# A change to a kernel

A Trainium2 kernel in raw Bass. Each change is traced through the code before it is run; then its result is given, and at the end why.

## The inputs

From the reference program:

~~~python
D_MODEL = 1024
BATCH = 1
SEQ = 256
DEPTH = 2
N_MIXERS = 2
N_A_LAYERS = (DEPTH + 1) // 2
N_B_LAYERS = DEPTH // 2
EPS = 1e-6
D_FF = ((8 * D_MODEL // 3 + 127) // 128) * 128
A_DK = 128
A_DV = 128
A_HEADS = D_MODEL // A_DK
A_CONV = 4
A_CHUNK = 64
B_HD = 64
B_HEADS = D_MODEL // B_HD
B_KV_HEADS = 4
B_WINDOW = 128
B_BLOCK = 128
DEPTH_2 = 1
N_META = 16
CHUNK = 128
META_PAD = (-N_META) % CHUNK
RET_HEADS = 8
RET_DK = 64
RET_DV = 128
RET_QK_W = RET_HEADS * RET_DK
RET_V_W = RET_HEADS * RET_DV
MLA_HEADS = 8
MLA_Q_RANK = 384
MLA_KV_RANK = 256
MLA_NOPE = 64
MLA_ROPE = 32
MLA_DV = 64
MLA_QK = MLA_NOPE + MLA_ROPE
D_FF_2 = ((-(-8 * D_MODEL // 3) + 255) // 256) * 256
ROPE_BASE = 10000.0
RMS_EPS = 1e-6
GN_EPS = 1e-5
SPLIT_SIZES = (RET_QK_W, RET_QK_W, RET_V_W, RET_V_W, MLA_Q_RANK, MLA_KV_RANK, MLA_ROPE, D_MODEL, D_MODEL)
SPLIT_IDX = tuple(int(s) for s in np.cumsum(SPLIT_SIZES)[:-1])
D_IN = int(sum(SPLIT_SIZES))
_drawn_inputs = setup_inputs
def setup_inputs(seed=0):
    out = dict(first_inputs(seed))
    for name, value in second_inputs(seed + 1).items():
        if name != "x":
            out[name + "_2"] = value
    return out
def setup_inputs(seed=0):
    import zlib
    import numpy as np
    out = dict(_drawn_inputs(seed))
    spreads = {}
    factors = {'ffn1_norm': 3.349,
     'ffn2_norm': 4.405,
     'a_out_norm': 4.481,
     'b_sinks': 2.785,
     'norm_mix_w_2': 3.897,
     'ret_gn_w_2': 8.0,
     'mla_q_norm_w_2': 8.0,
     'mla_kv_norm_w_2': 8.0,
     'norm_ffn_w_2': 13.318,
     'b_b_in': 4.777,
     'b_b_out': 4.677}
    for name, (base, spread) in spreads.items():
        noise = np.random.default_rng([zlib.crc32(name.encode()), seed]).standard_normal(out[name].shape)
        drawn = base * np.exp(spread * noise) if base else spread * noise
        out[name] = __import__('jax').numpy.asarray(drawn.astype(out[name].dtype))
    for name, factor in factors.items():
        out[name] = (out[name] * factor).astype(out[name].dtype)
    return out
~~~

## The kernel

This version passes the check below. Parts that the changes do not touch are left out, as marked.

~~~python
from contextlib import ExitStack
import numpy as np
import concourse.bass as bass
from concourse import mybir
F32 = mybir.dt.float32
R32 = mybir.dt.float32r
ALU = mybir.AluOpType
ACT = mybir.ActivationFunctionType
AX = mybir.AxisListType
P = 128
D = 1024
KB = D // P
SEQ = 256
META = 16
TOK = SEQ + META
FF = 2816
HB = FF // P
UNITS = HB // 2
EPS = 1e-6
SLOTS = 4
WIDE = 256
# ... lines 22 to 42 left out
FFN_SPLIT = [6, 6, 5, 5]
# ... lines 44 to 81 left out
VEC_ROWS, VEC_N = {}, 0
# ... lines 83 to 86 left out
    VEC_ROWS[_name] = VEC_N
    VEC_N += _n
CONV_N = 4 * A_QKV // P
NORM_OF = {"F0": "ffn1_norm_0", "A": "mix_norm_0", "F1": "ffn2_norm_0", "F2": "ffn1_norm_1", "B": "mix_norm_1",
# ... lines 91 to 133 left out
def build(nc, dram, out, stages=STAGES):
    ctx = ExitStack()
    with ctx:
        sem_of = {}
        def sem(name):
            if name not in sem_of:
                sem_of[name] = ctx.enter_context(nc.semaphore(name))
            return sem_of[name]
# ... lines 142 to 146 left out
        def place(name, shape, dt=F32, at=None):
            size = 4 * int(np.prod(shape[1:]))
            off = cursor[0] if at is None else at
            if at is None:
                cursor[0] = off + (size + 31) // 32 * 32
            assert off + size <= arena_bytes, (name, off, size)
            top[0] = max(top[0], off + size)
            return nc.alloc_sbuf_tensor_at(name, list(shape), dt, offset=ARENA0 + off)
        BT = 4 * TOK
        raw = place("raw", [P, SLOTS, KB * WIDE])
        whi = place("whi", [P, SLOTS, KB * WIDE], R32)
        wlo = place("wlo", [P, SLOTS, KB * WIDE], R32)
        x = place("x", [P, KB, TOK])
        u_at = cursor[0]
# ... lines 161 to 163 left out
        h2 = place("h2", [P, HB, 2, TOK], R32)
        hhi, hlo = h2[:, :, 0, :], h2[:, :, 1, :]
        std = place("std", [P, TOK])
        rstd = place("rstd", [P, TOK])
        scr_at = cursor[0]
        sq = place("sq", [P, KB, TOK])
        gate_s = place("gate_s", [P, 2, TOK])
# ... lines 171 to 174 left out
        vec = place("vec", [P, VEC_N])
        conv = place("conv", [P, CONV_N])
        eps_t = place("eps_t", [P, 32])
        w_both = eps_t[:, 16:16 + KB]
        kept = {n: place(n, [P, P]) for n in KEPT}
        ident, ones, meanw = kept["ident"], kept["ones"], kept["meanw"]
        m_at = cursor[0]
        ps = ctx.enter_context(nc.psum_tensor("ps", [P, 8, 512], F32))
        slots, first_slot = [], {}
        for st in stages:
            first_slot[st] = len(slots)
            slots += STAGE_SLOTS[st]()
        w_landed = [sem(f"w_landed{i}") for i in range(SLOTS)]
        w_hi = sem("w_hi")
        w_lo = sem("w_lo")
        w_used = sem("w_used")
        PARTS = 4
        MORE = PARTS
        l_half = sem("l_half")
# ... lines 194 to 198 left out
        def load_slot(sp, g, i=None, per=0, dcol=0):
            name, k0, nk, c0, wide = slots[g]
            s = g % SLOTS
            if g == 0 and not per:
                src = dram[name].rearrange("(k p) n -> p k n", p=P)
                for j in range(PARTS):
                    dst = raw[:, 0, part(j)].rearrange("p (k n) -> p k n", k=2)
                    sp.dma_start(dst, src[:, 2 * j:2 * j + 2, bass.ds(c0, wide)]).then_inc(w_landed[j], 16)
                return
            if g < SLOTS and not per:
                sp.wait_ge(w_landed[s], 16)
            if g >= SLOTS or per:
                sp.wait_ge(w_lo, MORE + g - SLOTS + 1 + (per * i if per else 0))
# ... lines 212 to 214 left out
            if g == 1 and not per:
                sp.dma_start(dst[:, 0:nk // 2], src[:, 0:nk // 2]).then_inc(l_half, 16)
                src, dst = src[:, nk // 2:nk], dst[:, nk // 2:nk]
            sp.dma_start(dst, src).then_inc(w_landed[s], 16)
        def round_slot(act, g, i=None, per=0, n=None):
            s, n = g % SLOTS, n or elems(g)
            step = per * i if per else 0
            act.wait_ge(w_landed[s], 16 * (g // SLOTS + (2 if s else 1)) + (16 * (per // SLOTS) * i if per else 0))
            if g >= SLOTS:
                act.wait_ge(w_used, g - SLOTS + 1 + step)
            nc.scalar.activation(whi[:, s, 0:n], raw[:, s, 0:n], ACT.Copy).then_inc(w_hi, 1)
        def rest_slot(dve, g, i=None, per=0, n=None, half=None):
            s, n = g % SLOTS, n or elems(g)
            dve.wait_ge(w_hi, MORE + g + 1 + (per * i if per else 0))
            c = slice(0, n) if half is None else slice(half * n // 2, (half + 1) * n // 2)
            ins = nc.vector.tensor_tensor(wlo[:, s, c], raw[:, s, c], whi[:, s, c].bitcast(F32), ALU.subtract)
            if half != 0:
                ins.then_inc(w_lo, 1)
        class Ahead:
            def __init__(self, eng, split):
                self.eng, self.split, self.done, self.half = eng, split, 0, 0
            def step(self, g):
                if self.done < min(g, len(slots)):
                    self.split(self.eng, self.done, half=self.half)
                    self.done, self.half = self.done + self.half, 1 - self.half
            def to(self, g):
                if self.half:
                    self.step(g)
                while self.done < min(g, len(slots)):
# ... lines 244 to 250 stand in the diff
            c = 0
            for b, o in enumerate(outs):
                m = widths[b] if widths else P
                for k in range(nk):
                    if ready and b == 0 and k % ready[2] == 0:
                        pe.wait_ge(ready[0], ready[1] + k // ready[2] + 1)
# ... lines 257 to 262 stand in the diff
                    hi, lo = rhs[0][:, k_first + k, tok], rhs[1][:, k_first + k, tok]
                    nc.tensor.matmul(o, whi[:, s, w], hi, start=(first and k == 0), stop=False)
                    nc.tensor.matmul(o, whi[:, s, w], lo, start=False, stop=False)
                    ins = nc.tensor.matmul(o, wlo[:, s, w], hi, start=False, stop=(last and k == nk - 1))
                c += m
                if block_done is not None and b == 0:
                    ins.then_inc(block_done, 1)
            ins.then_inc(w_used, 1)
        norm_no = {}
        for st in list(stages) + ["end"]:
            norm_no[st] = len(norm_no)
        tok_of = {st: slice(0, TOK) if st == "R" else slice(META, TOK) for st in STAGES}
        tok_of["end"] = slice(META, TOK)
        QT = slice(META, TOK)
        Q_TILES = [(META, P), (META + P, P)]
        s_x = sem("s_x")
        s_uhi = sem("s_uhi")
        s_ulo = sem("s_ulo")
        s_sq = sem("s_sq")
        s_sq2 = sem("s_sq2")
        s_both = sem("s_both")
        s_fold = sem("s_fold")
        s_sum = sem("s_sum")
        s_std = sem("s_std")
        s_rstd = sem("s_rstd")
        SUM_BANK = 7
        no_split = ("N", "end")
        in_two = ("F0", "A", "B", "N", "R", "end")
        def sums_to(st, through=False):
            return sum(2 if q in in_two else 1 for q in norm_no if norm_no[q] < norm_no[st] + through)
        def folds_to(st):
            return sum(3 if q in in_two else 4 for q in norm_no if norm_no[q] < norm_no[st])
# ... lines 295 to 299 left out
        def scaled_high(act, st, c):
            tok, w0 = tok_of[st], VEC_ROWS[NORM_OF[st if st in NORM_OF else "end"]]
            act.wait_ge(s_x, 4 * norm_no[st] + c + 1)
# ... lines 303 to 307 left out
        def sq_count(st):
            return 4 * (norm_no[st] - (norm_no[st] > norm_no["R"]))
        def squares_of(st):
            return sq2 if st == "R" else sq
        def only_squares(act, st, c):
            tok, n = tok_of[st], 4 * norm_no[st] + c
            if n >= 4:
                act.wait_ge(s_sum, sums_to(st))
            nc.scalar.activation(sq[:, 2 * c:2 * c + 2, tok], x[:, 2 * c:2 * c + 2, tok], ACT.Square).then_inc(s_sq, 1)
        def low_part(dve, st, c):
            tok, w0 = tok_of[st], VEC_ROWS[NORM_OF[st]]
# ... lines 319 to 324 left out
        def fold_squares(pool, st):
            tok, n, sq = tok_of[st], folds_to(st), squares_of(st)
            pairs = (1, 2) if st in in_two else (1, 2, 3)
            for i, c in enumerate(pairs):
                if st == "R":
                    pool.wait_ge(s_sq2, c + 1)
                else:
                    pool.wait_ge(s_sq, sq_count(st) + c + 1)
                if i:
                    pool.wait_ge(s_fold, n + i)
                nc.gpsimd.tensor_tensor(sq[:, 0:2, tok], sq[:, 0:2, tok], sq[:, 2 * c:2 * c + 2, tok],
                                        ALU.add).then_inc(s_fold, 1)
            pool.wait_ge(s_fold, n + len(pairs))
            nc.gpsimd.tensor_tensor(sq[:, 0, tok], sq[:, 0, tok], sq[:, 1, tok], ALU.add).then_inc(s_fold, 1)
        def add_squares(pe, st, last):
            tok, n, sq, two = tok_of[st], folds_to(st), squares_of(st), st in in_two
            bank = SUM_BANK - (st == "R")
            if last:
                if st == "R":
                    pe.wait_ge(s_sq2, 4)
                else:
                    pe.wait_ge(s_sq, sq_count(st) + 4)
            else:
                pe.wait_ge(s_fold, n + (3 if two else 4))
            for k in (6, 7) if last else (0,):
                ins = nc.tensor.matmul(ps[:, bank, tok], ones[:, :], sq[:, k, tok], start=not last, stop=(k == 7 or not two))
            ins.then_inc(s_sum, 1)
# ... lines 352 to 371 left out
        def stage_opening(pe, st, first, second, between=None):
# ... lines 373 to 393 left out
            pe.wait_ge(s_x, 4 * norm_no["N" if st == "R" else st] + 4)
# ... lines 395 to 400 left out
        def sums(pe, st):
            add_squares(pe, st, False)
            if st in in_two:
                add_squares(pe, st, True)
        def root(act, st):
            tok = tok_of[st]
            act.wait_ge(s_sum, sums_to(st, True))
            if norm_no[st]:
                act.wait_ge(s_rstd, norm_no[st])
            nc.scalar.activation(std[:, tok], ps[:, SUM_BANK, tok], ACT.Sqrt, scale=1.0 / D,
                                 bias=eps_t[:, 0:1]).then_inc(s_std, 1)
        def reciprocal_root(dve, st):
            tok = tok_of[st]
            dve.wait_ge(s_std, norm_no[st] + 1)
            nc.vector.reciprocal(rstd[:, tok], std[:, tok]).then_inc(s_rstd, 1)
        def over_pair(ap, shape):
            return ap.unsqueeze(1).broadcast_to(shape)
# ... lines 418 to 424 stand in the diff
        s_add = sem("s_add")
        s_low = sem("s_low")
        s_hid = sem("s_hid")
        s_hhi = sem("s_hhi")
        s_h = sem("s_h")
        ffn_no = {}
        for st in stages:
            if st[0] == "F":
                ffn_no[st] = len(ffn_no)
        def halves(bank):
            return ps[:, bank, :].rearrange("p (a t) -> p a t", a=2)
        def glu_banks(u):
            return 4 * (u % 2)
        def glu_products(pe, st, u, i=None, between=None):
            g, tok, b0 = first_slot[st] + 2 * u, tok_of[st], glu_banks(u)
            per = 4 if i is not None else 0
            if u >= 1 or i is not None:
                pe.wait_ge(s_up, UNITS * ffn_no[st] + u + (2 * i if i is not None else 0))
# ... lines 443 to 447 left out
        def glu_silu(act, st, u, i=None):
            n, k, k4 = UNITS * ffn_no[st] + u, (2 * i if i is not None else 0), (4 * i if i is not None else 0)
            g, tok, b0 = first_slot[st] + 2 * u, tok_of[st], glu_banks(u)
# ... lines 451 to 453 left out
            nc.scalar.activation(gate_s[:, :, tok], ps[:, b0:b0 + 2, SEQ:], ACT.Copy).then_inc(s_low, 1)
# ... lines 455 to 457 left out
            nc.scalar.activation(gate_a[:, :, tok], gate_s[:, :, tok], ACT.Silu).then_inc(s_act, 1)
            act.wait_ge(w_used, g + 2 + k4)
            nc.scalar.activation(up_s[:, :, tok], ps[:, b0 + 2:b0 + 4, SEQ:], ACT.Copy).then_inc(s_low, 1)
        def glu_hidden(dve, st, u, i=None):
            tok, b0 = tok_of[st], glu_banks(u)
# ... lines 463 to 465 left out
            add = (2 * UNITS + 4) * ffn_no[st] + 2 * u + 2 * k
            dve.wait_ge(s_low, 2 * (n + k) + 1)
            nc.vector.tensor_tensor(gate_s[:, :, tok], ps[:, b0:b0 + 2, 0:SEQ], gate_s[:, :, tok], ALU.add).then_inc(s_add, 1)
            dve.wait_ge(s_add, add + 1)
            nc.vector.tensor_tensor(gate_s[:, :, tok], gate_s[:, :, tok], r, ALU.mult).then_inc(s_gate, 1)
            dve.wait_ge(s_low, 2 * (n + k) + 2)
            nc.vector.tensor_tensor(up_s[:, :, tok], ps[:, b0 + 2:b0 + 4, 0:SEQ], up_s[:, :, tok], ALU.add).then_inc(s_up, 1)
            dve.wait_ge(s_up, n + 2 + k)
            nc.vector.tensor_tensor(up_s[:, :, tok], up_s[:, :, tok], r, ALU.mult).then_inc(s_add, 1)
            dve.wait_ge(s_add, add + 2)
# ... lines 476 to 481 left out
            nc.vector.tensor_tensor(hlo[:, blocks, tok], hid[:, :, tok], hhi[:, blocks, tok].bitcast(F32),
                                    ALU.subtract).then_inc(s_h, 1)
        def out_g0(st, n_pair):
            return first_slot[st] + len(STAGE_SLOTS[st]()) - 4 * n_pair
        def out_banks(c, st=None):
            if st == "A":
                return (4, 0, 4, 2)[c]
            return (5, 2)[c % 2] if st == "B" else 4 - 2 * (c % 2)
        def split_by(st, n_pair, c):
            return out_g0(st, n_pair) + (n_pair * (c + 1) + 2 if n_pair > 1 else 4 if c < 2 else 6)
        def out_update(dve, st, nxt, c, n_pair, scale):
            g, tok, b0 = out_g0(st, n_pair) + n_pair * c, QT, out_banks(c, st)
            if st != "F4" or c < 3:
                dve.wait_ge(w_used, g + n_pair)
            if st == "B":
                for b in range(2):
                    k = 2 * c + b
                    w = VEC_ROWS["b_b_out"] + k
                    ins = nc.vector.scalar_tensor_tensor(x[:, k, tok], ps[:, b0 + b, tok], vec[:, w:w + 1],
                                                         x[:, k, tok], ALU.add, ALU.add)
                ins.then_inc(s_x, 1)
                return
# ... lines 504 to 518 stand in the diff
                dve.wait_ge(s_add, (2 * UNITS + 4) * ffn_no[st] + 2 * UNITS + c + 1)
                nc.vector.scalar_tensor_tensor(xs, ps[:, b0:b0 + 2, 0:SEQ], scale, xs, ALU.mult, ALU.add).then_inc(s_x, 1)
                return
            nc.vector.scalar_tensor_tensor(xs, ps[:, b0:b0 + 2, tok], scale, xs, ALU.mult, ALU.add).then_inc(s_x, 1)
        def next_of(st):
            n = list(stages) + ["end"]
            return n[n.index(st) + 1]
        def ffn_load(sp, st):
            g0 = first_slot[st]
            for g in range(g0, g0 + 2 if g0 >= SLOTS else g0 + 6):
                load_slot(sp, g)
            lo = 0 if g0 >= SLOTS else 1
            with sp.Fori(lo, UNITS // 2) as i:
                for j in range(4):
                    load_slot(sp, g0 + 2 + j, i, per=4, dcol=2 * WIDE)
            with sp.Fori(0, 2) as i:
                for j in range(8):
                    load_slot(sp, g0 + 2 * UNITS + j, i, per=8, dcol=2 * WIDE)
        def ffn_act(act, st, ahead):
            g0, nxt = first_slot[st], next_of(st)
# ... lines 539 to 548 left out
        def both_squares(act, c):
            w0 = VEC_ROWS[NORM_OF["N"]]
            act.wait_ge(s_x, 4 * norm_no["N"] + c + 1)
# ... lines 552 to 558 left out
            for k in (2 * c, 2 * c + 1):
                ins = nc.scalar.activation(sq2[:, k, QT], x[:, k, QT], ACT.Square, scale=vec[:, w0 + k:w0 + k + 1])
# ... lines 561 to 566 left out
            ins.then_inc(s_ulo, 1)
        def meta_split(dve):
            f, r = [VEC_ROWS[NORM_OF[st]] for st in ("N", "R")]
            nc.vector.tensor_tensor(w_both, vec[:, f:f + KB], vec[:, r:r + KB], ALU.mult).then_inc(s_both, 1)
            t, hi, lo = sq2[:, :, 0:META], uhi[:, :, 0:META], ulo[:, :, 0:META]
            w = vec[:, r:r + KB].unsqueeze(2).broadcast_to([P, KB, META])
            nc.vector.tensor_tensor(t, x[:, :, 0:META], w, ALU.mult).then_inc(s_both, 1)
            dve.wait_ge(s_both, 2)
            nc.vector.tensor_copy(hi, t).then_inc(s_both, 1)
            dve.wait_ge(s_both, 3)
            nc.vector.tensor_tensor(lo, t, hi.bitcast(F32), ALU.subtract).then_inc(s_both, 1)
# ... lines 578 to 587 stand in the diff
                ins = nc.scalar.activation(y[:, k, QT], x[:, k, QT], ACT.Copy, scale=vec[:, w0 + k:w0 + k + 1])
            ins.then_inc(s_yw, 1)
        def out_act(act, st, nxt, n_pair, ahead):
            for c in range(4):
                ahead.to(split_by(st, n_pair, c))
                if nxt == "end":
                    end_squares(act, c)
                elif nxt == "N":
                    both_squares(act, c)
                else:
                    squares(act, nxt, c)
        def ffn_dve(dve, st, ahead):
            g0, nxt = first_slot[st], next_of(st)
            ahead.to(g0 + 4)
            reciprocal_root(dve, st)
            dve.wait_ge(s_rstd, norm_no[st] + 1)
            glu_hidden(dve, st, 0)
            with dve.Fori(0, UNITS // 2) as i:
# ... lines 606 to 613 left out
        def out_dve(dve, st, nxt, n_pair, scale, ahead):
            for c in range(4):
                if st not in ("B", "R"):
                    ahead.to(split_by(st, n_pair, c))
                out_update(dve, st, nxt, c, n_pair, scale)
                ahead.to(split_by(st, n_pair, c))
                if nxt == "N":
                    low_of_both(dve, c)
                elif nxt not in no_split:
                    low_part(dve, nxt, c)
        def ffn_pe(pe, st):
            g0, tok, nxt = first_slot[st], tok_of[st], next_of(st)
            if st == stages[0]:
                first_blocks(pe)
                sums(pe, st)
            else:
                rest = stage_opening(pe, st, (g0, [halves(b) for b in range(2)]), (g0 + 1, [halves(2 + b) for b in range(2)]))
                rest().then_inc(w_used, 1)
                sums(pe, st)
            with pe.Fori(0, UNITS // 2) as i:
                glu_products(pe, st, 1, i, between=lambda: pe.wait_ge(s_std, norm_no[st] + 1))
# ... lines 635 to 640 stand in the diff
                    k, b0 = 0, out_banks(c)
# ... lines 642 to 649 stand in the diff
            for c in range(4):
                if c >= 2:
                    pe.wait_ge(s_x, 4 * norm_no[nxt] + c - 1)
                k, b0 = 0, out_banks(c)
                for m, n in enumerate(splits):
                    slot_blocks(pe, g0 + len(splits) * c + m, [ps[:, b0 + b, tok] for b in range(2)], rhs, tok=tok,
                                k_first=k, first=(m == 0), last=(m == len(splits) - 1), ready=ready if c == 0 else None)
                    k += n
        y = place("y", [P, KB, TOK], at=scr_at + KB * BT)
        warm = place("warm", [P, 512], at=h_at + 40 * BT)
        std1 = place("std1", [P, TOK], at=h_at + 33 * BT)
# ... lines 661 to 667 stand in the diff
            for c in range(4):
                act.dma_start(x[:, 2 * c:2 * c + 2, :], dram["x"][:, 2 * c:2 * c + 2, :]).then_inc(l_x[c], 16)
        def other_loads(pool):
            for c in range(4):
                pool.wait_ge(l_x[c], 16)
                nc.gpsimd.memset(eps_t[:, 4 + c:5 + c], 0.0).then_inc(s_x, 1)
            for name in KEPT:
                pool.dma_start(kept[name][:, :], dram[name]).then_inc(l_ones, 16)
            pool.dma_start(conv[:, :], dram["vectors"][:, VEC_N:]).then_inc(la_tab, 16)
        def first_pe(pe):
            pe.wait_ge(s_up, 1)
            for i in range(3):
                nc.tensor.matmul(ps[:, 6, :], warm[:, 0:P], warm[:, :], start=True, stop=True)
        def first_dve(dve, ahead):
            nc.vector.memset(eps_t[:, 0:1], EPS)
            nc.vector.memset(eps_t[:, 1:2], GN_EPS)
            nc.vector.memset(eps_t[:, 2:3], 1.0)
# ... lines 685 to 691 left out
            for c in range(2):
                h = slice(c * HALF, (c + 1) * HALF)
                dve.wait_ge(w_hi, PARTS + c + 1)
                nc.vector.tensor_tensor(wlo[:, 1, h], raw[:, 1, h], whi[:, 1, h].bitcast(F32), ALU.subtract).then_inc(w_lo, 1)
            ahead.done = 2
        def first_act(act, ahead):
# ... lines 698 to 700 left out
            for c in range(PARTS):
                act.wait_ge(w_landed[c], 16)
                nc.scalar.activation(whi[:, 0, part(c)], raw[:, 0, part(c)], ACT.Copy).then_inc(w_hi, 1)
                scaled_high(act, stages[0], c)
            for c in range(2):
# ... lines 706 to 710 left out
                nc.scalar.activation(whi[:, 1, h], raw[:, 1, h], ACT.Copy).then_inc(w_hi, 1)
# ... lines 712 to 714 left out
        def both_roots_act(act):
            act.wait_ge(s_both, 6)
            nc.scalar.activation(std[:, :], std[:, :], ACT.Sqrt).then_inc(s_std, 1)
            nc.scalar.activation(std1[:, QT], ps[:, SUM_BANK, QT], ACT.Sqrt, scale=1.0 / D, bias=eps_t[:, 0:1]).then_inc(s_std, 1)
        def both_roots_dve(dve):
            m2 = ps[:, SUM_BANK - 1, :]
            dve.wait_ge(s_sum, sums_to("N", True))
            dve.wait_ge(s_rstd, norm_no["N"])
            nc.vector.tensor_scalar(rstd[:, QT], ps[:, SUM_BANK, QT], EPS / D, EPS * EPS, ALU.mult, ALU.add).then_inc(s_both, 1)
            dve.wait_ge(s_sum, sums_to("R", True))
            dve.wait_ge(s_both, 5)
            nc.vector.tensor_scalar(std[:, 0:META], m2[:, 0:META], 1.0 / D, EPS, ALU.mult, ALU.add)
            nc.vector.scalar_tensor_tensor(std[:, QT], m2[:, QT], 1.0 / D, rstd[:, QT], ALU.mult, ALU.add).then_inc(s_both, 1)
            dve.wait_ge(s_std, norm_no["N"] + 1)
            nc.vector.reciprocal(rstd[:, :], std[:, :]).then_inc(s_rstd, 1)
        def text_root(dve):
            dve.wait_ge(s_std, norm_no["R"] + 1)
            nc.vector.reciprocal(std1[:, QT], std1[:, QT]).then_inc(s_rstd, 1)
        def text_scaled(dve, c):
            w0 = VEC_ROWS[NORM_OF["N"]]
            dve.wait_ge(s_rstd, norm_no["R"] + 1)
            dve.wait_ge(s_sq2, 4)
            for k in (2 * c, 2 * c + 1):
# ... lines 738 to 770 stand in the diff
        a_off = [m_at]
        def small(name, shape, dt=F32):
            size = (4 * int(np.prod(shape[1:])) + 31) // 32 * 32
            t = place(name, shape, dt, at=a_off[0])
            a_off[0] += size
            return t
        if "A" in stages:
            a_tab = {n: small(f"at_{n}", [P, P if n in ("cum", "a_mask") else 64]) for n in TABLES_OF["A"]}
            a_sz = small("a_sz", [P, AH, SEQ])
            a_dec = small("a_dec", [P, 2, 4, P])
            a_pre = place("a_pre", [P, 2, 2, SEQ + 4], at=scr_at + KB * BT)
# ... lines 782 to 827 left out
        sa = {n: sem("sa_" + n) if "A" in stages else None for n in (
# ... lines 829 to 858 left out
        def a_pool(pool):
            for n in TABLES_OF["A"]:
                pool.dma_start(a_tab[n][:, :], dram[n]).then_inc(la_tab, 16)
            pool.wait_ge(s_x, 4 * norm_no["A"] + 4)
            pool.dma_start(a_par[:, 0, :], dram["a_A_log"].broadcast_to([P, AH])).then_inc(la_tab, 16)
            pool.dma_start(a_par[:, 1, :], dram["a_dt_bias"].broadcast_to([P, AH])).then_inc(la_tab, 16)
# ... lines 865 to 879 left out
        def a_pe(pe):
# ... lines 881 to 919 left out
            def turn_y(i):
# ... lines 921 to 928 left out
                if i >= 2:
                    pe.wait_ge(sa["xt"], i - 1)
# ... lines 931 to 972 left out
            for q in range(steps + 1):
                if q < steps:
                    g = q % AG
                    pe.wait_ge(sa["xt"], q + 1)
# ... lines 977 to 1016 left out
            pe.wait_ge(sa["xt"], steps)
# ... lines 1018 to 1048 left out
            gd = g0 + 17
# ... lines 1050 to 1066 left out
            pe.wait_ge(w_lo, MORE + gd + 1)
# ... lines 1068 to 1072 left out
            pe.wait_ge(w_lo, MORE + gd + 2)
# ... lines 1074 to 1077 left out
            for c in range(2, 4):
                pe.wait_ge(w_lo, MORE + gd + c + 1)
                pe.wait_ge(s_x, 4 * norm_no[next_of("A")] + c - 1)
                out_part(c, [0, 1], range(0, KB)).then_inc(w_used, 1)
        def a_act(act, ahead):
# ... lines 1083 to 1089 left out
            def turned(p):
                act.wait_ge(sa["tt"], p)
                bank, n = pair_bank_of(p), 2 * ((p - 1) % 4)
                src = four(bank)
                if p <= 8:
                    for t in range(2):
                        for b in range(2):
                            ins = nc.scalar.activation(a_junk[:, p % 4, 2 * t + b], src[:, 2 * t + b], ACT.Square,
                                                       accum_out=a_ss[:, (p - 1) // 4, t, n + b:n + b + 1])
                    if p <= 4:
                        kt = a_kt[:, :, :].rearrange("p (t h) c -> p t h c", t=2)
                        ins = nc.scalar.activation(kt[:, :, n:n + 2], src.rearrange("p (t b) c -> p t b c", t=2), ACT.Copy)
                else:
                    for t in range(2):
                        for b in range(2):
                            ins = nc.scalar.activation(a_vb[:, AH * t + n + b], src[:, 2 * t + b], ACT.Copy,
                                                       scale=a_sn[:, t, n + b:n + b + 1])
                ins.then_inc(sa["te"], 1)
# ... lines 1108 to 1116 left out
            def inverse_turned(r):
                act.wait_ge(sa["yt"], r + 1)
                g, rows = r % AG, slice(0, P) if r < steps - AG else slice(0, 64)
                nc.scalar.activation(a_X[rows, 4 * g:4 * g + 4], four64((2, 0)[r % 2], rows), ACT.Copy).then_inc(sa["xt"], 1)
# ... lines 1121 to 1290 left out
                    nc.vector.tensor_tensor(a_b[:, :, :], a_G[:, 0:2, :], a_sp[:, :, 0:AH], ALU.add).then_inc(sa["sp"], 1)
# ... lines 1292 to 1362 left out
                nc.vector.tensor_copy(a_S[:, 4 * q:4 * q + 4], four(SCAN_BANK["S", q])).then_inc(sa["scv"], 1)
# ... lines 1364 to 1382 left out
        if "B" in stages:
# ... lines 1384 to 1400 left out
            B_IN = (0, 5, 2)
# ... lines 1402 to 1421 left out
        def b_pe(pe):
# ... lines 1423 to 1477 left out
            gd = g0 + 6
            def out_part(c, blocks, ks):
                b0 = out_banks(c, "B")
# ... lines 1481 to 1525 left out
        def b_act(act, ahead):
# ... lines 1527 to 1531 left out
            w0 = VEC_ROWS["b_b_in"]
# ... lines 1533 to 1540 left out
            for i in range(PAIRS + LAG + 1):
# ... lines 1542 to 1557 left out
                if i < PAIRS:
# ... lines 1559 to 1561 left out
                    for e in range(2):
                        h = 2 * i + e
                        for t in range(2):
                            nc.scalar.activation(b_p[:, i % 3, e, Q_PARTS[t]], b_s[:, i % 2, e, Q_PARTS[t]], ACT.Exp, scale=-1.0,
                                                 bias=b_nm[:, h, t:t + 1], accum_out=b_sum[:, h, t:t + 1])
# ... lines 1567 to 1569 left out
        def b_dve(dve, ahead):
# ... lines 1571 to 1575 left out
            for m in range(3):
# ... lines 1577 to 1581 left out
                b0 = B_IN[m]
# ... lines 1583 to 1712 left out
        M_BANK = (0, 6)
# ... lines 1714 to 1752 left out
        def r_pe(pe):
# ... lines 1754 to 1808 left out
            for m in range(HEAD0):
                if m >= 3:
                    pe.wait_ge(sr["in"], m - 2)
                b0 = in_bank(m)
# ... lines 1813 to 1887 left out
            s, nk = (gu + 1) % SLOTS, 2
# ... lines 1889 to 1947 left out
            def mla_product(c, ks):
                s, b0 = (gm + c) % SLOTS, M_BANK[c % 2]
# ... lines 1950 to 2007 left out
        def r_act(act, ahead):
# ... lines 2009 to 2020 left out
            def high_heads(i):
                act.wait_ge(sr["y"], 2 * i + 2)
                nc.scalar.activation(r_yh[:, i:i + 5:4, QT], r_srg[:, 2 * i:2 * i + 2, QT], ACT.Copy).then_inc(sr["yh"], 1)
# ... lines 2024 to 2028 left out
            for m in range(HEAD0):
                ahead.to(g0 + m + 3)
                if 5 <= m <= 8:
# ... lines 2032 to 2036 left out
                    nc.scalar.activation(r_v[0:META, 2, f].rearrange("p (b c) -> p b c", b=2), ps[0:META, 6:8, 2 * P:3 * P],
                                         ACT.Copy).then_inc(sr["vc"], 1)
# ... lines 2039 to 2042 left out
            nc.scalar.activation(r_csq[:, 3:5, :], r_c[:, 3:5, :], ACT.Square).then_inc(sr["csq"], 1)
            for m in range(HEAD0, IN_R):
# ... lines 2045 to 2047 left out
                if 1 <= h <= RH:
# ... lines 2049 to 2051 left out
                    nc.scalar.activation(r_o[:, y_of(h - 1), 0:SEQ], ps[:, 2, at:at + SEQ], ACT.Copy).then_inc(sr["oc"], 1)
# ... lines 2053 to 2057 left out
                if m == HEAD0 + 4:
                    act.wait_ge(sr["bn"], RH)
                    nc.scalar.activation(r_rs[:, 0:4, :], r_mv[:, 0:4, :, 1], ACT.Sqrt, bias=eps_t[:, 1:2]).then_inc(sr["sdv"], 1)
# ... lines 2061 to 2065 left out
                if h == RH:
                    act.wait_ge(sr["bn"], 2 * RH)
                    nc.scalar.activation(r_rs[:, 4:8, :], r_mv[:, 4:8, :, 1], ACT.Sqrt, bias=eps_t[:, 1:2]).then_inc(sr["sdv"], 1)
                if m == HEAD0 + RH:
                    act.wait_ge(sr["cn"], 2)
                    act.wait_ge(sr["o"], RH)
                    nc.scalar.activation(r_cqh[:, :, QT], r_c[:, 0:3, QT], ACT.Copy).then_inc(sr["ch"], 1)
                    nc.scalar.activation(r_ckh[:, :, tok], r_c[:, 3:5, :], ACT.Copy).then_inc(sr["ch"], 1)
# ... lines 2074 to 2082 left out
                nc.scalar.activation(dst, r_t[:, m % 2, :, QT], ACT.Tanh, scale=0.5).then_inc(sr["act"], 1)
# ... lines 2084 to 2088 left out
            nc.scalar.activation(r_kc[NOPE:MQK, :, :], kr, ACT.Copy).then_inc(sr["kc"], 1)
            act.wait_ge(w_used, gu + 1)
            kv = r_kc[0:NOPE, :, :].rearrange("p (b e) t -> p b e t", e=2)
            nc.scalar.activation(kv[:, :, 1, :], ps[NOPE:P, 0:4, tok], ACT.Copy).then_inc(sr["kc"], 1)
            ahead.to(gr + 2)
            gm = gr + 4
            for h in range(MH + 2):
                if h < MH:
# ... lines 2097 to 2099 left out
                    for t in range(2):
                        ins = nc.scalar.activation(r_p[:, h % 2, t, :], ps[:, t, tok], ACT.Exp, scale=MQK ** -0.5,
                                                   bias=r_st[:, 1, h, t:t + 1], accum_out=r_st[:, 2, h, t:t + 1])
# ... lines 2103 to 2108 left out
                if 1 <= h <= MH:
# ... lines 2110 to 2113 left out
                    nc.scalar.activation(r_pt2[0:META, g % 2, :], ps[0:META, 3, 0:SEQ], ACT.Copy).then_inc(sr["pta"], 1)
                if h >= 3 and h % 2 == 1:
                    pair = (h - 3) // 2
                    act.wait_ge(sr["ov"], pair + 1)
                    nc.scalar.activation(r_oh[:, pair, QT], ps[:, 4 + pair % 2, 0:SEQ], ACT.Copy).then_inc(sr["oh"], 1)
                ahead.to(gr + 2 + (h + 1) // 2 + (h >= 6) + (h == 8))
            go = gm + 4
            for c in range(4):
                ahead.to(go + (1, 2, 2, 3)[c])
                act.wait_ge(sr["ga"], c + 1)
                nc.scalar.activation(r_mh[:, 2 * c:2 * c + 2, QT], r_gm[:, 2 * c:2 * c + 2, QT], ACT.Copy, scale=0.5).then_inc(sr["mh"], 1)
            out_act(act, "R", next_of("R"), 1, ahead)
        def r_dve(dve, ahead):
# ... lines 2127 to 2129 left out
            dve.wait_ge(s_rstd, norm_no["N"] + 1)
# ... lines 2131 to 2136 left out
            def rope(src, rot, cos, sin, dst, tmp, s_done):
# ... lines 2138 to 2141 left out
                nc.vector.tensor_tensor(dst, tmp[0], tmp[1], ALU.add).then_inc(s_done, 1)
# ... lines 2143 to 2181 left out
            def evicted(m):
# ... lines 2183 to 2185 left out
                b0 = in_bank(m)
# ... lines 2187 to 2203 left out
            def gate_of(m):
# ... lines 2205 to 2207 left out
                nc.vector.scalar_tensor_tensor(s2, s2, 1.0, r_t[:, m % 2, :, QT], ALU.add, ALU.mult).then_inc(sr["sg"], 1)
# ... lines 2209 to 2229 left out
            for m in range(HEAD0, IN_R):
# ... lines 2231 to 2235 left out
                if m == 17 or m == 20:
                    half = slice(0, 4) if m == 17 else slice(4, 8)
                    dve.wait_ge(sr["sdv"], 1 + m // 20)
                    nc.vector.reciprocal(r_rs[:, half, :], r_rs[:, half, :]).then_inc(sr["rs"], 1)
# ... lines 2240 to 2263 left out
                if m == 17 or m == 18:
# ... lines 2265 to 2267 left out
                    nc.vector.reciprocal(r_csd[:, i, tm], r_csd[:, i, tm]).then_inc(sr["cl"], 1)
# ... lines 2269 to 2286 left out
            def turned_sum(c):
# ... lines 2288 to 2290 left out
                nc.vector.tensor_tensor(q4, q4, r_rt[c][rr, :, :], ALU.add).then_inc(sr["qr"], 1)
# ... lines 2292 to 2299 left out
            for h in range(MH + 3):
# ... lines 2301 to 2324 left out
                if h < MH:
                    dve.wait_ge(sr["ex"], h + 1)
                    nc.vector.reciprocal(r_st[:, 3, h, 0:2], r_st[:, 2, h, 0:2]).then_inc(sr["rp"], 1)
# ... lines 2328 to 2336 left out
            def gated(c):
                s2 = slice(2 * c, 2 * c + 2)
                dve.wait_ge(w_used, gm + c + 1)
                nc.vector.scalar_tensor_tensor(r_gm[:, s2, QT], r_gm[:, s2, QT], 1.0, ps[:, M_BANK[c % 2]:M_BANK[c % 2] + 2, 0:SEQ],
                                               ALU.add, ALU.mult).then_inc(sr["gm"], 1)
# ... lines 2342 to 2361 left out
        def _(sp):
            for st in stages:
                if st[0] == "F":
                    ffn_load(sp, st)
                elif st in mixer_load:
                    mixer_load[st](sp)
            last_store(sp)
        @block.gpsimd
        def _(pool):
            other_loads(pool)
            for st in stages:
                if st == "R":
                    r_tables(pool)
# ... lines 2375 to 2381 stand in the diff
        def _(act):
            ahead = Ahead(act, round_slot)
            first_loads(act)
            first_act(act, ahead)
            for st in stages:
                if st[0] == "F":
                    ffn_act(act, st, ahead)
                elif st == "N":
                    continue
                else:
                    mixer_act[st](act, ahead)
            last_act(act)
# ... lines 2394 to 2416 left out
def kernel(**inputs):
# ... lines 2418 to 2432 left out
    q = arrays["w_uq_2"].reshape(Q_RANK, MH, MQK)
    half = NOPE + ROPE // 2
    arrays["w_uq_2"] = np.concatenate([q, q[:, :, half:], q[:, :, NOPE:half]], 2).reshape(Q_RANK, MH * P)
    for name in ("final_norm", "norm_mix_w_2", "norm_ffn_w_2", "norm_final_w_2", "ret_gn_w_2", "mla_q_norm_w_2",
                 "mla_kv_norm_w_2", "a_out_norm", "b_b_in", "b_b_out"):
        vectors[name] = columns(f(name))
    arrays["vectors"] = np.concatenate([vectors[name] for name in VEC_ROWS] + [vectors["a_w_conv"]], 1)
    for name in ("a_A_log", "a_dt_bias", "b_sinks", "ret_decay_fwd_2", "ret_decay_bwd_2"):
        arrays[name] = f(name).reshape(1, -1)
    arrays.update(constants())
    arrays = {k: np.ascontiguousarray(v) for k, v in arrays.items()}
# ... lines 2444 to 2450 stand in the diff
~~~

## The check

Each version is built for the chip and then run in the instruction-level simulator with its race detector on. The run must end, and the outputs must be finite and agree with the reference within bounds. A version can fail by a data race, a semaphore race, a deadlock, NaN or inf, wrong values, a read of memory that it has not written, or a refusal by the build. The simulator fills memory that was never written with NaN and refuses most reads of bytes that still belong to an earlier tile.

## Change 1, to the kernel above

~~~diff
--- before.py
+++ after.py
@@ -244,7 +244,7 @@
                     self.split(self.eng, self.done)
                     self.done += 1
         def slot_blocks(pe, g, outs, rhs, widths=None, i=None, per=0, k_first=0, first=True, last=True, tok=None,
-                        ready=None, block_done=None):
+                        ready=None, block_done=None, plain=None):
             name, k0, nk, c0, wide = slots[g]
             s = g % SLOTS
             pe.wait_ge(w_lo, MORE + g + 1 + (per * i if per else 0))
@@ -257,6 +257,11 @@
                     w = slice(k * wide + c, k * wide + c + m)
                     if len(rhs) == 1:
                         both = rhs[0][:, k_first + k, :, tok]
+                        if b == plain:
+                            nc.tensor.matmul(o[:, 0], whi[:, s, w], both[:, 0], start=(first and k == 0), stop=False)
+                            nc.tensor.matmul(o[:, 0], whi[:, s, w], both[:, 1], start=False, stop=False)
+                            ins = nc.tensor.matmul(o[:, 0], wlo[:, s, w], both[:, 0], start=False, stop=(last and k == nk - 1))
+                            continue
                         nc.tensor.matmul(o, whi[:, s, w], both, start=(first and k == 0), stop=False)
                         ins = nc.tensor.matmul(o[:, 0], wlo[:, s, w], both[:, 0], start=False, stop=(last and k == nk - 1))
                         continue
@@ -418,7 +423,9 @@
         s_first = sem("s_first")
         s_xh = sem("s_xh")
         s_yw = sem("s_yw")
-        s_yp = sem("s_yp")
+        s_yt = sem("s_yt")
+        s_yf = sem("s_yf")
+        s_yd = sem("s_yd")
         s_gate = sem("s_gate")
         s_act = sem("s_act")
         s_up = sem("s_up")
@@ -504,15 +511,16 @@
             xs = x[:, 2 * c:2 * c + 2, tok]
             if st == "F4" and c == 3:
                 n = (2 * UNITS + 4) * ffn_no[st] + 2 * UNITS + c
-                for b in range(2):
-                    xb = x[:, 2 * c + b, tok]
-                    if b == 0:
-                        dve.wait_ge(s_first, 4)
-                    else:
-                        dve.wait_ge(w_used, g + n_pair)
-                    nc.vector.scalar_tensor_tensor(xb, ps[:, b0 + b, SEQ:], scale, xb, ALU.mult, ALU.add).then_inc(s_add, 1)
-                    dve.wait_ge(s_add, n + b + 1)
-                    nc.vector.scalar_tensor_tensor(xb, ps[:, b0 + b, 0:SEQ], scale, xb, ALU.mult, ALU.add).then_inc((s_xh, s_x)[b], 1)
+                xb = x[:, 6, tok]
+                dve.wait_ge(s_first, 4)
+                nc.vector.scalar_tensor_tensor(xb, ps[:, b0, SEQ:], scale, xb, ALU.mult, ALU.add).then_inc(s_add, 1)
+                dve.wait_ge(s_add, n + 1)
+                nc.vector.scalar_tensor_tensor(xb, ps[:, b0, 0:SEQ], scale, xb, ALU.mult, ALU.add).then_inc(s_xh, 1)
+                dve.wait_ge(w_used, g + n_pair)
+                for t, (t0, size) in enumerate(Q_TILES):
+                    xt = x[:, 7, t0:t0 + size]
+                    nc.vector.scalar_tensor_tensor(xt, ps[:, b0 + 1, t * P:t * P + size], scale, xt, ALU.mult,
+                                                   ALU.add).then_inc(s_x, 1)
                 return
             if st[0] == "F":
                 nc.vector.scalar_tensor_tensor(xs, ps[:, b0:b0 + 2, SEQ:], scale, xs, ALU.mult, ALU.add).then_inc(s_add, 1)
@@ -578,10 +586,13 @@
         def end_squares(act, c):
             w0 = VEC_ROWS[NORM_OF["end"]]
             if c == 3:
+                nc.scalar.activation(eps_t[:, 9:10], eps_t[:, 2:3], ACT.Sqrt)
                 act.wait_ge(s_xh, 1)
-                nc.scalar.activation(sq[:, 6, QT], x[:, 6, QT], ACT.Square)
-                act.wait_ge(s_x, 4 * norm_no["end"] + 4)
-                nc.scalar.activation(sq[:, 7, QT], x[:, 7, QT], ACT.Square).then_inc(s_sq, 1)
+                nc.scalar.activation(sq[:, 6, QT], x[:, 6, QT], ACT.Square).then_inc(s_sq, 1)
+                nc.scalar.activation(y[:, 6, QT], x[:, 6, QT], ACT.Copy, scale=vec[:, w0 + 6:w0 + 7]).then_inc(s_yw, 1)
+                for t, (t0, size) in enumerate(Q_TILES):
+                    act.wait_ge(s_x, 4 * norm_no["end"] + 4 + t)
+                    nc.scalar.activation(sq[:, 7, t0:t0 + size], x[:, 7, t0:t0 + size], ACT.Square).then_inc(s_sq, 1)
                 return
             squares(act, "end", c)
             for k in (2 * c, 2 * c + 1):
@@ -635,6 +646,18 @@
                 glu_products(pe, st, 2, i)
             gd, n0 = g0 + 2 * UNITS, UNITS * ffn_no[st]
             pe.wait_ge(s_up, n0 + UNITS)
+            if st == "F4":
+                for c in range(4):
+                    pe.wait_ge(s_x, 4 * norm_no[nxt] + c - 1)
+                    k, b0 = 0, out_banks(c)
+                    for m, n in enumerate(FFN_SPLIT):
+                        if c == 0:
+                            pe.wait_ge(s_h, n0 + (k + n + 1) // 2)
+                        end = m == len(FFN_SPLIT) - 1
+                        slot_blocks(pe, gd + 4 * c + m, [halves(b0 + b) for b in range(2)], (h2,), tok=tok, k_first=k,
+                                    first=(m == 0), last=end, block_done=s_first if end else None, plain=1 if c == 3 else None)
+                        k += n
+                return
             with pe.Fori(0, 2) as i:
                 for c in range(2):
                     pe.wait_ge(s_x, 4 * norm_no[nxt] + c - 1 + 2 * i)
@@ -642,8 +665,7 @@
                     for m, n in enumerate(FFN_SPLIT):
                         pe.wait_ge(s_h, n0 + (k + n + 1) // 2)
                         slot_blocks(pe, gd + 4 * c + m, [halves(b0 + b) for b in range(2)], (h2,), tok=tok,
-                                    i=i, per=8, k_first=k, first=(m == 0), last=(m == len(FFN_SPLIT) - 1),
-                                    block_done=s_first if st == "F4" and m == len(FFN_SPLIT) - 1 else None)
+                                    i=i, per=8, k_first=k, first=(m == 0), last=(m == len(FFN_SPLIT) - 1))
                         k += n
         def out_pe(pe, st, splits, rhs, ready=None):
             g0, tok, nxt = out_g0(st, len(splits)), QT, next_of(st)
@@ -661,7 +683,10 @@
         l_vec, l_ones, la_tab = sem("l_vec"), sem("l_ones"), sem("la_tab")
         l_x = [sem(f"l_x{c}") for c in range(4)]
         LA = 16 * (len(TABLES_OF["A"]) + 3)
-        s_y = sem("s_y")
+        y_out = place("y_out", [P, 2, D], at=u_at)
+        y_ss = place("y_ss", [P, 4], at=u_at + 4 * 2 * D)
+        diag7 = gate_s[:, 0, 0:P]
+        Y_BANKS = [(0, 1), (6, 4)]
         s_out = sem("s_out")
         def first_loads(act):
             act.dma_start(vec[:, :], dram["vectors"][:, 0:VEC_N]).then_inc(l_vec, 16)
@@ -738,33 +763,64 @@
                 ins = nc.vector.scalar_tensor_tensor(x[:, k, QT], x[:, k, QT], vec[:, w0 + k:w0 + k + 1], std1[:, QT], ALU.mult,
                                                      ALU.mult)
             ins.then_inc(s_x, 1)
+        def last_pool(pool):
+            w7 = VEC_ROWS[NORM_OF["end"]] + 7
+            pool.wait_ge(s_h, UNITS * (ffn_no["F4"] + 1))
+            nc.gpsimd.tensor_tensor(diag7, ident[:, :], vec[:, w7:w7 + 1].broadcast_to([P, P]), ALU.mult)
+            fold_squares(pool, "end")
+            n = folds_to("end") + 3
+            pool.wait_ge(s_sq, sq_count("end") + 4)
+            pool.wait_ge(s_fold, n)
+            nc.gpsimd.tensor_tensor(sq[:, 0, QT], sq[:, 0, QT], sq[:, 6, QT], ALU.add).then_inc(s_fold, 1)
+        def last_pe(pe):
+            def turned(k, t):
+                t0 = Q_TILES[t][0]
+                return nc.tensor.transpose(ps[:, Y_BANKS[k // 4][t], k % 4 * P:k % 4 * P + P], y[:, k, t0:t0 + P], ident[:, :])
+            for c in range(2):
+                pe.wait_ge(s_yw, c + 1)
+                for k in ((0, 1), (2,))[c]:
+                    for t in range(2):
+                        turned(k, t)
+            pe.wait_ge(s_fold, folds_to("end") + 4)
+            for t, (t0, size) in enumerate(Q_TILES):
+                nc.tensor.matmul(ps[:, SUM_BANK, t:t + 1], sq[:, 0, t0:t0 + size], ones[:, 0:1], start=True, stop=False)
+            for t, (t0, size) in enumerate(Q_TILES):
+                pe.wait_ge(s_sq, sq_count("end") + 5 + t)
+                ins = nc.tensor.matmul(ps[:, SUM_BANK, t:t + 1], sq[:, 7, t0:t0 + size], ones[:, 0:1], start=False, stop=True)
+            ins.then_inc(s_sum, 1)
+            for t in range(2):
+                turned(3, t).then_inc(s_yt, 1)
+            pe.wait_ge(s_yw, 4)
+            for t, (t0, size) in enumerate(Q_TILES):
+                for k in range(4, 7):
+                    turned(k, t)
+                nc.tensor.matmul(ps[:, Y_BANKS[1][t], 3 * P:4 * P], x[:, 7, t0:t0 + size], diag7, start=True,
+                                 stop=True).then_inc(s_yt, 1)
+        def last_act(act):
+            act.wait_ge(s_sum, sums_to("end") + 1)
+            nc.scalar.activation(y_ss[:, 0:2], ps[:, SUM_BANK, 0:2], ACT.Sqrt, scale=1.0 / D, bias=eps_t[:, 0:1]).then_inc(s_std, 1)
+            act.wait_ge(s_rstd, norm_no["end"] + 1)
+            for hf in range(2):
+                act.wait_ge(s_yt, 2 * hf + 2)
+                nc.scalar.activation(y_out[:, 1, 512 * hf:512 * hf + 512], ps[:, Y_BANKS[hf][1], :], ACT.Copy,
+                                     scale=y_ss[:, 3:4]).then_inc(s_yf, 1)
+            act.wait_ge(s_yf, 2)
+            act.dma_start(out[P:2 * P, 512:1024], y_out[:, 1, 512:1024]).then_inc(s_out, 16)
         def last_dve(dve):
-            reciprocal_root(dve, "end")
+            dve.wait_ge(s_std, norm_no["end"] + 1)
+            nc.vector.reciprocal(y_ss[:, 2:4], y_ss[:, 0:2]).then_inc(s_rstd, 1)
             dve.wait_ge(s_rstd, norm_no["end"] + 1)
-            for c in range(3):
-                dve.wait_ge(s_yw, c + 1)
-                yc = y[:, 2 * c:2 * c + 2, QT]
-                nc.vector.tensor_tensor(yc, yc, over_pair(rstd[:, QT], [P, 2, SEQ]), ALU.mult).then_inc(s_y, 1)
-        def last_pool(pool):
-            w0, yc = VEC_ROWS[NORM_OF["end"]], y[:, 6:8, QT]
-            w = vec[:, w0 + 6:w0 + 8].unsqueeze(2).broadcast_to([P, 2, SEQ])
-            pool.wait_ge(s_xh, 1)
-            pool.wait_ge(s_x, 4 * norm_no["end"] + 4)
-            nc.gpsimd.tensor_tensor(yc, x[:, 6:8, QT], w, ALU.mult).then_inc(s_yp, 1)
-            pool.wait_ge(s_yp, 1)
-            pool.wait_ge(s_rstd, norm_no["end"] + 1)
-            nc.gpsimd.tensor_tensor(yc, yc, over_pair(rstd[:, QT], [P, 2, SEQ]), ALU.mult).then_inc(s_yp, 1)
-        def last_pe(pe):
-            sums(pe, "end")
-        def last_act(act):
-            root(act, "end")
+            for hf in range(2):
+                dve.wait_ge(s_yt, 2 * hf + 1)
+                nc.vector.tensor_scalar(y_out[:, 0, 512 * hf:512 * hf + 512], ps[:, Y_BANKS[hf][0], :], y_ss[:, 2:3], None,
+                                        ALU.mult).then_inc(s_yd, 1)
         def last_store(sp):
-            for c in range(4):
-                if c < 3:
-                    sp.wait_ge(s_y, c + 1)
-                else:
-                    sp.wait_ge(s_yp, 2)
-                sp.dma_start(out[:, 2 * c:2 * c + 2, :], y[:, 2 * c:2 * c + 2, META:]).then_inc(s_out, 16)
+            sp.wait_ge(s_yd, 1)
+            sp.dma_start(out[0:P, 0:512], y_out[:, 0, 0:512]).then_inc(s_out, 16)
+            sp.wait_ge(s_yf, 1)
+            sp.dma_start(out[P:2 * P, 0:512], y_out[:, 1, 0:512]).then_inc(s_out, 16)
+            sp.wait_ge(s_yd, 2)
+            sp.dma_start(out[0:P, 512:1024], y_out[:, 0, 512:1024]).then_inc(s_out, 16)
             sp.wait_ge(s_out, 64)
         mixer_load, mixer_pool, mixer_act, mixer_dve, mixer_pe = {}, {}, {}, {}, {}
         AG = 4
@@ -2375,7 +2431,6 @@
                 fold_squares(pool, st)
                 if st in mixer_pool:
                     mixer_pool[st](pool)
-            fold_squares(pool, "end")
             last_pool(pool)
             pool.wait_ge(l_ones, 48)
         @block.scalar
@@ -2444,7 +2499,7 @@
     nc = bacc.Bacc("TRN2", target_bir_lowering=False, num_devices=1)
     dram = {k: nc.dram_tensor(f"in_{k}", v.shape, mybir.dt.from_np(v.dtype), kind="ExternalInput").ap()
             for k, v in arrays.items()}
-    out = nc.dram_tensor("out_y", (P, KB, SEQ), F32, kind="ExternalOutput").ap()
+    out = nc.dram_tensor("out_y", (SEQ, D), F32, kind="ExternalOutput").ap()
     build(nc, dram, out)
     r = run_bass_kernel_spmd(nc, [{f"in_{k}": v for k, v in arrays.items()}], core_ids=[0])
-    return np.ascontiguousarray(r.results[0]["out_y"].transpose(2, 1, 0).reshape(1, SEQ, D))
+    return np.ascontiguousarray(r.results[0]["out_y"].reshape(1, SEQ, D))
~~~

### Trace

1. Hunks in order.
 - `slot_blocks` gains `plain`: for that block all three products go to `o[:, 0]`.
 - Semaphores: `s_yp` goes; `s_yt`, `s_yf`, `s_yd` come.
 - `out_update`, F4, c=3: block 6 in two steps, block 7 in two token tiles; `s_x`, `s_xh`, `s_add`; banks 2 and 3.
 - `end_squares`, c=3: a Sqrt into `eps_t[:, 9:10]`, `sq[:, 6]`, `y[:, 6]`, two halves of `sq[:, 7]`; `s_sq`, `s_yw`.
 - `ffn_pe`: F4's down products unrolled over c=0..3, with `s_first`, `plain=1` at c=3.
 - The loop for other stages loses `block_done`.
 - `s_y` goes; `y_out` and `y_ss` at `u_at`, `diag7` in `gate_s`, `Y_BANKS` (0,1),(6,4).
 - `last_pool`, `last_pe`, `last_act`, `last_dve`, `last_store` are rewritten.
 - The Pool block drops its own `fold_squares(pool, "end")`; the output becomes (SEQ, D).

2. `plain`. At c=3 the blocks are b=0 (bank 2) and b=1 (bank 3). For b=1 the products hi·hi, hi·lo and lo·hi all accumulate in columns 0..255, with `start` only at the first slot and k=0. Does the `continue` lose an increment? It continues the k loop only; `ins` is set, and `ins.then_inc(w_used, 1)` follows the blocks. `s_first` is raised at b=0, once for each c, so `dve.wait_ge(s_first, 4)` is met at c=3. DVE reads `ps[:, b0 + 1, t * P:t * P + size]`, columns 0..127 and 128..255, exactly what was written.

3. Unrolled slots. The index `gd + 4 * c + m` runs gd..gd+15, the same slots as `i=0,1` with `per=8`. The `s_x` waits are 4N-1, 4N, 4N+1, 4N+2, with N = `norm_no["end"]`; the old loop gives the same through `c - 1 + 2 * i`. The `s_h` waits stay at c=0, and later trips follow them on the same queue. This closes.

4. `s_x` and `s_sq` counts. F4 raises `s_x` once for each of c=0..2 (to 4N+3), then twice (4N+4, 4N+5). Act waits for `4 * norm_no["end"] + 4 + t`, that is +4 and +5. With S = `sq_count("end")`, `s_sq` reaches S+3 by c=2, S+4 with `sq[:, 6]`, then S+5 and S+6. Pool waits S+4 before adding block 6; PE waits S+5+t. These agree.

5. Fold counts. "end" is in `in_two`, so the pairs are 1 and 2: two increments plus the fold of `sq[:, 1]` into `sq[:, 0]`, which is three. `n = folds_to("end") + 3` is waited for, then the add of `sq[:, 6]` makes +4, which PE waits for. `fold_squares` is now called inside `last_pool`, so it still runs once. This closes.

6. `diag7`. Which bytes are these, and who else writes them? `diag7 = gate_s[:, 0, 0:P]`. `scr_at = cursor[0]` stands directly before `sq = place("sq", [P, KB, TOK])` and `gate_s = place("gate_s", [P, 2, TOK])`. The `sq` size is 4·8·272 = 8704 bytes, a multiple of 32, so `gate_s` begins at scr_at+8704. `y = place("y", [P, KB, TOK], at=scr_at + KB * BT)` has BT = 4·272 = 1088, so it begins at scr_at+8704 as well. Therefore `diag7` covers the same 512 bytes as `y[:, 0, 0:128]`.

7. Who writes `y[:, 0]`? `end_squares` at c=0 runs `nc.scalar.activation(y[:, k, QT], ...)` for k=0 and 1; QT is 16..271. The overlap with `diag7` is columns 16..127, 112 words on every partition. Does anything order the two writers? Pool waits only `pool.wait_ge(s_h, UNITS * (ffn_no["F4"] + 1))`. The `diag7` write carries no increment; the next increment on Pool is in `fold_squares`, whose first wait is `s_sq` at S+2, raised by Act's c=1 squares, after Act has passed the c=0 copy into `y`. So no signal of Pool that follows the `diag7` write can exist before Act's c=0 write. In the other direction, Pool does not wait on `s_yw` or `s_sq` before it writes `diag7`. The two writes are unordered both ways.

8. Could an unseen line in `squares` order them? The body is left out, but a wait there on a later Pool increment would deadlock at c=0, since that increment needs the c=1 squares. An ordering of Act behind `s_h` gives nothing, because Pool is also merely behind `s_h`. The suspicion stands: a write-write conflict on SBUF between GpSimd and ScalarE. PE's transposes of `y[:, 0]` after `s_yw >= 1` read the same bytes without waiting for Pool either. In value terms `diag7` would lose columns 16..127 to `y`, or `y` would lose them to `diag7`.

9. The sums in `last_pe`. Both tiles open with `start=True` in bank 7: column 0, then column 1. Only afterwards does `start=False` add `sq[:, 7]` to each. The Trainium skill's PSUM page states that a first matmul clears the written bits of the whole 2 KiB bank over the quadrants it writes, and that two groups open together there cannot both do so. The t=1 opening clears column 0's bit, so the second matmul at t=0 overwrites instead of adding. On the chip the first 128 tokens would keep only block 7's squares: finite, wrong. This is a second fault, met later.

10. Remaining banks. Banks 0 and 1 were last used by glu unit 10, and PE has waited for `s_up` at n0+UNITS. Bank 4 held c=2's outputs; its first transpose follows `s_yw >= 4`, which Act raises after `s_xh`, after DVE's c=2 update. Bank 6 has no later reader than the glu units. The `start=True` of the `diag7` product clears bits, not the finished transposes' data. These close.

11. Operands and outputs. `x[:, 7, ...]` as stationary and `diag7` as moving are both fp32, giving [128 tokens, 128 features]. Pool reads only SBUF. `y_out` takes 8192 bytes and `y_ss` 16 more; both lie within 8704 bytes, the size of one [P, 8, 272] buffer. The layout after `u_at` is left out, but F4's products are over by then. The four stores of [128, 512] each add 16, and SP waits for 64. `s_yt` runs to 4: 2 after k=3, then one per tile; the waits 2·hf+1 and 2·hf+2 match.

12. Ranking. The unordered writes of `diag7` and `y[:, 0]` hold on any schedule and occur at F4's first output chunk, before the bank 7 sums. The detector should report them first. On the chip, the lost diagonal and the overwritten partial sum would both give wrong values. The forecast is a data race in SBUF.

Verdict before the run: it fails with a data race (chance of passing: 3 in 100).

### Result

The version failed with a data race.

~~~text
RaceCondition: Single-core race (core 0)
WRITE(y_69) without proper synchronization with prior op WRITE(gate_s_58) which is Pool instruction #110, but this WRITE is only synchronized with Pool instructions through #109.
Prior Instruction I-1137 :  PL TensorTensor wait:S[s_h]>=55 out=[dt.float32@gate_s_58_set:[[544, 128], [1, 128]]] in=[dt.float32@ident_66_set:[[128, 128], [1, 128]], dt.float32@vec_63_set+79:[[114, 128], [0, 128]]] op=AluOpType.mult 
Current Instruction I-2746 : ACT Activation out=[dt.float32@y_69_set+16:[[2176, 128], [1, 256]]] in=[dt.float32@x_52_set+16:[[2176, 128], [1, 256]], 0, dt.float32@vec_63_set+72:[[114, 128], [1, 1]], 0] func=ActivationFunctionType.Copy 
~~~

## Trying a fix

Steps 6 to 8 found this: I-1137 is Pool's `diag7` write in `gate_s_58`; I-2746 is Act's c=0 copy into `y_69`, ordered only through Pool #109. `diag7` can take bytes that Act's copies do not write; block 7 of `y` is now unused. Step 9's bank 7 openings are mended too.

~~~diff
--- before.py
+++ after.py
@@ -686,5 +686,5 @@
         y_out = place("y_out", [P, 2, D], at=u_at)
         y_ss = place("y_ss", [P, 4], at=u_at + 4 * 2 * D)
-        diag7 = gate_s[:, 0, 0:P]
+        diag7 = y[:, 7, 0:P]
         Y_BANKS = [(0, 1), (6, 4)]
         s_out = sem("s_out")
@@ -785,5 +785,4 @@
             for t, (t0, size) in enumerate(Q_TILES):
                 nc.tensor.matmul(ps[:, SUM_BANK, t:t + 1], sq[:, 0, t0:t0 + size], ones[:, 0:1], start=True, stop=False)
-            for t, (t0, size) in enumerate(Q_TILES):
                 pe.wait_ge(s_sq, sq_count("end") + 5 + t)
                 ins = nc.tensor.matmul(ps[:, SUM_BANK, t:t + 1], sq[:, 7, t0:t0 + size], ones[:, 0:1], start=False, stop=True)
~~~

Act now writes only blocks 0 to 6 of `y`, so `diag7` in block 7 meets no copy. Pool's `s_h` wait likely covers the earlier user of those bytes, in left-out lines. Each column of bank 7 closes before the next opens, so the second `start=True` clears a bit no longer needed. No count moves. A hidden race in the new ending, perhaps under `y_out`, remains the main risk. Chance of passing: 82 in 100.

The patched version passed the check.

The pass shows that the detector finds no unordered access to `diag7` in block 7 of `y`, and that the outputs agree with the reference within bounds; the patched version was not run on a chip. It cures the race. The two hunks ran together, so neither is proven alone. Given up: the second bank 7 opening now waits for the first sum to close. The forecast's `s_h` cover of older users of those bytes is a guess at left-out lines.

## Why change 1 failed

Two engines may write the same bytes only if one waits on an increment that follows the other's write. Here no such wait exists in either direction. Before the change, the only part of `y` that Pool's tail wrote was `y[:, 6:8]`, after `s_xh` and `s_x`, and Act's copies stopped at block 5, so the two shared no bytes of `y`.

On a chip the outcome depends on timing. The overview page of the Trainium skill says the engines run in parallel and that unsynchronised access to the same memory is a real hazard; either `diag7` or `y[:, 0]` can be overwritten.

The trace in hindsight. The verdict before the run was right, by the reported cause. Steps 6 and 7 decided it. The result settles step 8's doubt about the left-out body of `squares`: whatever stands there, Act was synchronised only through #109.

Step 9's second fault, two sums opened with `start=True` in bank 7, was masked by the race and was never run by itself. The patched version does not have it: each sum closes before the next one opens.

Step 11 rested on a left-out layout after `u_at`. Step 10's reason for banks 0 and 1 is one unit short. `s_up` carries an extra increment from the start (`pe.wait_ge(s_up, 1)` in `first_pe`, and `dve.wait_ge(s_up, n + 2 + k)` straight after a unit's own increment), so the wait at n0+UNITS covers units up to 9 only. Unit 10 is covered by the last `s_h` wait at c=0, at n0+11, so the step's conclusion holds.

To carry over. When a change makes a scratch tensor out of an existing name, compute the byte offset of that name and of every other tensor placed, with `at=` or without it, then look for what orders every two accesses to the shared bytes of which at least one is a write.
